# A change to a kernel

A Trainium2 kernel in Tile. Each change is traced through the code before it is run; then its result is given, and at the end why.

## The inputs

From the reference program:

~~~python
D_MODEL = 1024
BATCH = 1
SEQ = 512
DEPTH = 1
N_MEM = 256
CHUNK = 128
A_GROUPS = 8
A_WIDTH = 1024
A_GROUP_DIM = A_WIDTH // A_GROUPS
B_HEADS = 10
B_WIDTH = 1280
B_HEAD_DIM = B_WIDTH // B_HEADS
CONV_WIDTH = 4
LRU_C = 8.0
C_HEADS = 4
C_HEAD_DIM = 256
C_WIDTH = C_HEADS * C_HEAD_DIM
N_BRANCH = 3
IN_WIDTH = 2 * A_WIDTH + 2 * B_WIDTH + C_WIDTH + N_BRANCH * D_MODEL
SPLIT_POINTS = (A_WIDTH, 2 * A_WIDTH, 2 * A_WIDTH + B_WIDTH, 2 * A_WIDTH + 2 * B_WIDTH,
                2 * A_WIDTH + 2 * B_WIDTH + C_WIDTH)
N_GROUPS = 4
EXPERTS_PER_GROUP = 4
N_EXPERTS = N_GROUPS * EXPERTS_PER_GROUP
TOP_K = 2
D_EXPERT = 256
ALPHA = (2 * DEPTH) ** 0.25
BETA = (8 * DEPTH) ** -0.25
LN_EPS = 1e-5
kernel_name = "hybrid_gmlp_rglru_memattn_hmoe_deepnorm"
_first_inputs = setup_inputs
_narrow_inputs = setup_inputs
~~~

The reference program's inputs, by name, type and shape:

~~~text
x: float32 [1, 512, 1024]
mem: float32 [1, 256, 1024]
ln_in_g: float32 [1024]
ln_in_b: float32 [1024]
ln_mem_g: float32 [1024]
ln_mem_b: float32 [1024]
w_in: float32 [1, 1024, 8704]
b_in: float32 [1, 8704]
ln_v_g: float32 [1, 1024]
ln_v_b: float32 [1, 1024]
w_s: float32 [1, 8, 128, 128]
b_s: float32 [1, 8, 128]
conv_w: float32 [1, 4, 1280]
conv_b: float32 [1, 1280]
w_a: float32 [1, 10, 128, 128]
b_a: float32 [1, 1280]
w_x: float32 [1, 10, 128, 128]
b_x: float32 [1, 1280]
lam: float32 [1, 1280]
w_kv: float32 [1, 1024, 2048]
p_a: float32 [1, 1024, 1024]
p_b: float32 [1, 1280, 1024]
p_c: float32 [1, 1024, 1024]
w_o: float32 [1, 1024, 1024]
b_o: float32 [1, 1024]
ln1_g: float32 [1, 1024]
ln1_b: float32 [1, 1024]
w_rg: float32 [1, 1024, 4]
b_rg: float32 [1, 4]
w_re: float32 [1, 1024, 16]
b_re: float32 [1, 16]
w_up: float32 [1, 16, 1024, 512]
w_down: float32 [1, 16, 256, 1024]
ln2_g: float32 [1, 1024]
ln2_b: float32 [1, 1024]
~~~

## The kernel

This version passes the check below. Parts that the changes do not touch are left out, as marked.

~~~python
import numpy as np
from contextlib import ExitStack
import concourse.bass as bass
import concourse.tile as tile
from concourse import mybir
from concourse.masks import make_identity
from concourse._compat import with_exitstack
F32 = mybir.dt.float32
F32R = mybir.dt.float32r
BF16 = mybir.dt.bfloat16
I32 = mybir.dt.int32
AF = mybir.ActivationFunctionType
ALU = mybir.AluOpType
AX = mybir.AxisListType
P = 128
D = 1024
KD = D // P
T = 512
NT = T // P
# ... lines 20 to 24 left out
E = 16
F = 256
NSTAT = 5
NDYN = E - NSTAT
NSPLIT = 2
SPLIT_AT = (5, 7)
NEXTRA = 7
NCOLX = NDYN + NSPLIT + NEXTRA
NREG = NDYN + NEXTRA + 1
ALPHA = 2.0 ** 0.25
EPS = 1e-5
# ... lines 36 to 39 left out
ROWS = ["ln_in_g", "ln_in_b", "ln_mem_g", "ln_mem_b", "b_v", "b_s",
# ... lines 41 to 46 left out
def trunk(ctx, tc, x, mem, rows, cols, wz, wkv, pac, pb8, pb2, wax, ws, wo, wr, br, we, out):
    nc = tc.nc
    pe, dve, act, pool, sp = nc.tensor, nc.vector, nc.scalar, nc.gpsimd, nc.sync
    const = ctx.enter_context(tc.tile_pool(name="const", bufs=1))
    small = ctx.enter_context(tc.tile_pool(name="small", bufs=3))
    hlp = ctx.enter_context(tc.tile_pool(name="hlp", bufs=5))
    yp = ctx.enter_context(tc.tile_pool(name="yp", bufs=1))
    psm = ctx.enter_context(tc.tile_pool(name="psm", bufs=4, space=bass.MemoryType.PSUM))
    psa = ctx.enter_context(tc.tile_pool(name="psa", bufs=4, space=bass.MemoryType.PSUM))
    dram = ctx.enter_context(tc.tile_pool(name="dram", bufs=1, space=bass.MemoryType.DRAM))
    op_ = ctx.enter_context(tc.tile_pool(name="op", bufs=5))
    rawp = ctx.enter_context(tc.tile_pool(name="rawp", bufs=2))
    xp = ctx.enter_context(tc.tile_pool(name="xp", bufs=4))
    def mmps():
        return psm.tile([P, 512], F32, name="mm")
    def auxps():
        return psa.tile([P, 512], F32, name="aux")
    def bcast(eng, pool_, r, name):
        t = pool_.tile([P, D], F32, name=name)
        i = ROWS.index(r)
        eng.dma_start(t, rows[i:i + 1, :].to_broadcast([P, D]))
        return t
    def split(hi, lo, src):
        act.copy(hi, src)
        dve.tensor_tensor(lo, src, hi.bitcast(F32), op=ALU.subtract)
    def load_raw(src, kt, n):
        raw = rawp.tile([P, 2048], F32, name="raw")
        sp.dma_start(raw[:, :kt * n], src)
        return raw[:, :kt * n].rearrange("p (k n) -> p k n", n=n)
    def split_raw(raw, kt, n, dst=None):
        step = 1024 // n
        parts = []
        for i, k0 in enumerate(range(0, kt, step)):
            ks = min(step, kt - k0)
            t = dst(i) if dst else hlp.tile([P, 2, 1024], F32R, name="hl")
            hi = t[:, 0, :ks * n].rearrange("p (k n) -> p k n", n=n)
            lo = t[:, 1, :ks * n].rearrange("p (k n) -> p k n", n=n)
            split(hi, lo, raw[:, k0:k0 + ks, :])
            parts.append((hi, lo))
        return lambda s, k: parts[k // step][s][:, k % step, :]
    def unit(src, kt, n, dst=None):
        return split_raw(load_raw(src, kt, n), kt, n, dst)
    PASSES = ((0, 0), (0, 1), (1, 0))
    def mm3(ps, a, b, first, last):
        for i, (sa_, sb_) in enumerate(PASSES):
            pe.matmul(ps, lhsT=a(sa_), rhs=b(sb_), start=first and i == 0, stop=last and i == 2)
    def ln_stats(src):
        st = small.tile([P, 2, 6], F32, name="bnst")
        for c in range(2):
            dve.bn_stats(st[:, c, :], src[:, c * 512:(c + 1) * 512])
# ... lines 97 to 108 stand in the diff
                ops.append(lambda: dve.scalar_tensor_tensor(s_[:, 0], z, v, z, op0=ALU.mult, op1=ALU.mult))
            else:
                ops.append(lambda: dve.tensor_tensor(s_[:, 0], z, z, op=ALU.mult))
                ops.append(lambda: dve.tensor_tensor(s_[:, 0], s_[:, 0], v, op=ALU.mult))
            ops.append(lambda c=c: dve.scalar_tensor_tensor(s_[:, 1], s_[:, 0], 10.0 / 3.0 * c * c, s_[:, 0],
                                                            op0=ALU.subtract, op1=ALU.mult))
            ops.append(lambda c=c: dve.scalar_tensor_tensor(z, s_[:, 1], 5.0 * c ** 4, z, op0=ALU.add, op1=ALU.mult))
        return z, ops
    def ln_rstd(mv, n=1):
        z, ops = rstd_ops(mv, n)
        weave(ops)
        return z
    def weave(chain, fill=()):
        done = 0
        for i, f in enumerate(chain):
            f()
            while done * len(chain) < (i + 1) * len(fill):
                fill[done]()
                done += 1
    def ln_begin(dst, src, g):
        mv = ln_stats(src)
        dve.scalar_tensor_tensor(dst, src, mv[:, 0:1], g, op0=ALU.subtract, op1=ALU.mult)
        return mv
    def ln_end(dst, mv, b):
        r = ln_rstd(mv)
        dve.scalar_tensor_tensor(dst, dst, r, b, op0=ALU.mult, op1=ALU.add)
    def layer_norm(dst, src, g, b):
        ln_end(dst, ln_begin(dst, src, g), b)
    ident = const.tile([P, P], F32, name="ident")
    make_identity(nc, ident)
    col = const.tile([P, NCOL], F32, name="col")
    ones = const.tile([P, 1], F32, name="ones")
    pool.memset(ones, 1.0)
    def cc(i):
# ... lines 143 to 149 stand in the diff
        return lambda s: xts[q][:, s, r * T:(r + 1) * T][:, sl]
    def transpose_split(src, dst_hi, dst_lo):
        for g in range(2):
            ps = auxps()
            for j in range(4):
                k = g * 4 + j
                pe.transpose(ps[:, j * P:(j + 1) * P], src[:, k * P:(k + 1) * P], ident)
            for q in range(2):
                pv = ps[:, q * 256:(q + 1) * 256].rearrange("p (k n) -> p k n", n=P)
                split(dst_hi(g * 2 + q), dst_lo(g * 2 + q), pv)
# ... lines 160 to 164 left out
    def ztile(ps, w, c):
        for k in range(KD):
            mm3(ps, lambda s: w(s, k)[:, c * P:(c + 1) * P], xT(k), k == 0, k == KD - 1)
    def o_tiles():
        ts = {}
        def o(s_, k):
            if k // 2 not in ts:
                ts[k // 2] = op_.tile([P, 2, 2, T], F32R, name="o")
# ... lines 173 to 176 left out
    def gates(br_i, d2, pool_, store):
        w = zunit(256)
        for c in range(2):
            j = 2 * d2 + c
            ps = mmps()
            ztile(ps, w, c)
            store[j] = pool_.tile([P, T], F32, name="gate", bufs=8)
            act.activation(store[j], ps, AF.Sigmoid, bias=cc(C_M + br_i * 8 + j))
    def project(br_i, d2, o, nk, punit, gate, mp):
        w = punit(d2)
        for c in range(2):
            ps = mmps()
# ... lines 189 to 194 left out
            else:
                tm = mp.tile([P, T], F32, name="tm", bufs=2)
                dve.tensor_tensor(tm, ps, gate[j], op=ALU.mult)
                dve.tensor_tensor(y[0][:, j, :], y[0][:, j, :], tm, op=ALU.add)
    def merge(br_i, o, nk, punit):
        gate = {}
        with tc.tile_pool(name="mp", bufs=1, reuse_waits="tile", side="right") as mp:
# ... lines 202 to 206 left out
    with ExitStack() as st_a:
        s0 = st_a.enter_context(tc.tile_pool(name="s0", bufs=1, reuse_waits="tile"))
        xts_ = []
        for t in range(NT):
            xts_.append(s0.tile([P, D], F32, name=f"x{t}"))
# ... lines 212 to 217 left out
        def load_w(pool_, name, n=1):
            t_ = pool_.tile([P, 2048], F32, name=name)
# ... lines 220 to 227 left out
        raws = [load_w(op_, "o", 2), load_w(hlp, "hl", 2)]
# ... lines 229 to 243 left out
        def split_w(i, h, eng):
            t_ = (op_ if i < 2 else hlp).tile([P, 2, 2, 512], F32R, name="o" if i < 2 else "hl")
            src = raws[i][:, 2 * h:2 * h + 2, :]
# ... lines 247 to 259 left out
        def vnorm(t):
            mv = ln_stats(v[:, t, :])
# ... lines 262 to 279 left out
        mv = ln_stats(xts_[0])
        rstd, ops = rstd_ops(mv)
        x0h = [slice(c * 256, (c + 1) * 256) for c in range(4)]
        weave(ops, [lambda c=c: dve.scalar_tensor_tensor(xts_[0][:, c], xts_[0][:, c], mv[:, 0:1], gi[:, c],
                                                         op0=ALU.subtract, op1=ALU.mult) for c in x0h])
# ... lines 285 to 359 left out
    with ExitStack() as sc_stack:
        sc = sc_stack.enter_context(tc.tile_pool(name="sc", bufs=1, reuse_waits="tile"))
        memT = sc.tile([P, 2, KD, NM], F32R, name="memT")
        with tc.tile_pool(name="sm", bufs=1, reuse_waits="tile") as sm_:
# ... lines 364 to 374 left out
        for h in range(CH):
# ... lines 376 to 404 left out
            for tp in range(2):
# ... lines 406 to 415 left out
                for t in (2 * tp, 2 * tp + 1):
                    act.activation(pr[:, t, :], ps[:, (t % 2) * NM:(t % 2 + 1) * NM], AF.Exp,
                                   bias=mx[:, t:t + 1], scale=1.0 / 16.0, accum_out=sm[:, t:t + 1])
# ... lines 419 to 421 left out
            pT = sc.tile([P, 2, 2, T], F32R, name="pT")
            for mi in range(2):
                ps = auxps()
                for t in range(NT):
                    pe.transpose(ps[:, t * P:(t + 1) * P], pr[:, t, mi * P:(mi + 1) * P], ident)
                split(pT[:, 0, mi, :], pT[:, 1, mi, :], ps)
            for et in range(2):
                ps = auxps()
# ... lines 430 to 432 left out
                split(oc(0, 2 * h + et), oc(1, 2 * h + et), ps)
# ... lines 434 to 436 left out
    wrg = const.tile([P, KD, 20], F32, name="wrg")
    cv = const.tile([P, 20], F32, name="cv")
    ncw = const.tile([P, 20], F32, name="ncw")
    NC2 = 2 * NT
    iof = const.tile([P, P], F32, name="iof")
    pool.iota(iof, pattern=[[1, P]], base=0, channel_multiplier=0, allow_small_or_imprecise_dtypes=True)
# ... lines 443 to 451 left out
    pool.affine_select(low, one, pattern=[[1, P]], compare_op=ALU.is_gt, fill=0.0, base=0,
                       channel_multiplier=-1)
    thr = const.tile([P, 4, 4], F32, name="thr")
    pool.memset(thr, 0.0)
    pool.affine_select(thr, thr, pattern=[[-1, 4], [1, 4]], compare_op=ALU.is_ge, fill=-1.2e-38, base=0,
                       channel_multiplier=0)
    one16 = const.tile([P, E], F32, name="one16")
    pool.memset(one16, 1.0)
    with tc.tile_pool(name="zp", bufs=1, reuse_waits="tile") as zp:
# ... lines 461 to 467 stand in the diff
        act.dma_start(brt, br.to_broadcast([P, 20]))
        dve.tensor_tensor(wrg, wrt, col[:, C_G1:C_G1 + KD, None].to_broadcast([P, KD, 20]), op=ALU.mult)
        wb = zp.tile([P, KD, 20], F32, name="wb")
        dve.tensor_tensor(wb, wrt, col[:, C_B1:C_B1 + KD, None].to_broadcast([P, KD, 20]), op=ALU.mult)
        ws2 = zp.tile([P, 2, 20], F32, name="ws2")
        for i, w_ in enumerate((wb, wrg)):
            dve.tensor_reduce(ws2[:, i, :], w_.rearrange("p k n -> p n k"), axis=AX.X, op=ALU.add)
        ps = auxps()
        pe.matmul(ps[:, :40], lhsT=ones.to_broadcast([P, P]), rhs=ws2.rearrange("p i n -> p (i n)"), start=True, stop=True)
# ... lines 477 to 479 left out
    lt = small.tile([P, 5, NH], F32, name="lt", bufs=1)
# ... lines 481 to 494 left out
    for i, s in enumerate((-8.0, 4.0)):
# ... lines 496 to 499 left out
    with tc.tile_pool(name="sb", bufs=1, reuse_waits="tile") as sb:
        ob = o_tiles()
        for hp in range(NH // 2):
            wx = zunit(256)
            xb = sb.tile([P, 2, T + 3], F32, name="xb")
            dve.memset(xb[:, :, 0:3], 0.0)
            xc = sb.tile([P, 2, T], F32, name="xc")
            for c in range(2):
                h = 2 * hp + c
                ps = mmps()
                ztile(ps, wx, c)
                act.activation(xb[:, c, 3:], ps, AF.Identity, bias=cc(C_X + h))
                dve.tensor_scalar(xc[:, c, :], xb[:, c, 0:T], cc(C_CW + h), cc(C_CB + h),
# ... lines 513 to 556 left out
    yh = so.tile([P, 2, KD, T], F32R, name="yh")
# ... lines 558 to 564 left out
    for d2 in range(4):
        project(2, d2, ob, NH, p_b, gate_b, mpb)
        for j in (2 * d2, 2 * d2 + 1):
            split(yh[:, 0, j, :], yh[:, 1, j, :], y[0][:, j, :])
    mpb_stack.close()
    def xdst(i):
        return xp.tile([P, 2, 1024], F32R, name="hl")
# ... lines 572 to 574 left out
    raws, regs = {}, {}
    counts = {"up": 0, "dn": 0, "prep": 0}
    def load_unit(key, u):
        if u < 2:
            c = counts["up"]
            counts["up"] += 1
            if c >= 8 and c % 6 == 2 and key < E:
                t = mo.tile([P, 2048], F32, name="rawx")
            else:
                t = op_.tile([P, 2048], F32, name="o")
        else:
            c = counts["dn"]
            counts["dn"] += 1
            if c % 3 == 1 and key < E:
                t = mlate.tile([P, 2048], F32, name="raw3")
            else:
                t = rawp.tile([P, 2048], F32, name="raw")
        if key < NSTAT:
            w = we[E - 1 - key:E - key]
        else:
            if key not in regs:
                src = blk["eid"][0:1, key - NSTAT:key - NSTAT + 1] if key < E else blk["eix"][0:1, key - E:key - E + 1]
                regs[key] = sp.value_load(src, min_val=0, max_val=E - 1)
# ... lines 598 to 610 stand in the diff
        t = wus[key][i]
        src = raws[key, i // 2][:, (i % 2) * 1024:(i % 2 + 1) * 1024]
        (eng or dve).tensor_tensor(t[:, 1, c0:c1], src[:, c0:c1], t[:, 0, c0:c1].bitcast(F32), op=ALU.subtract)
    def prep_half(key, i, lo_eng=None):
        prep_hi(key, i)
        prep_lo(key, i, lo_eng)
    late = ExitStack()
    late.enter_context(tc.manual_schedule())
    for u in range(3):
        load_unit(0, u)
    so2 = so_stack.enter_context(tc.tile_pool(name="so2", bufs=1, reuse_waits="tile"))
    g1 = bcast(sp, so2, "ln1_g", "g1")
    b1 = bcast(sp, so2, "ln1_b", "b1")
    for e in (1, 2):
        for u in range(3):
            load_unit(e, u)
    load_unit(3, 0)
    x1 = yp.tile([P, NT, D], F32, name="y")
    stats, mvs, rstds, routed = {}, {}, {}, {}
    def wo_mm(i, ps, k0, k1):
        n, t = divmod(i, NT)
        for k in range(k0, k1):
            w = wos[2 * n + k // 4]
            mm3(ps, lambda s: yh[:, s, k, t * P:(t + 1) * P], lambda s: w(s, k % 4), k == 0, k == KD - 1)
    def wo_add(i, ps):
        n, t = divmod(i, NT)
        dve.tensor_tensor(x1[:, t, n * 512:(n + 1) * 512], ps, xrs[i], op=ALU.add)
    def wo_stats(i):
        n, t = divmod(i, NT)
        if n == 0:
            stats[t] = small.tile([P, 2, 6], F32, name="bnst1", bufs=4)
        dve.bn_stats(stats[t][:, n, :], x1[:, t, n * 512:(n + 1) * 512])
    def r_tr(i):
        n, t = divmod(i, NT)
        x1T = so.tile([P, 4, P], F32, name="x1T", bufs=1)
        ps = auxps()
        for j in range(4):
            pe.transpose(ps[:, j * P:(j + 1) * P], x1[:, t, (4 * n + j) * P:(4 * n + j + 1) * P], ident)
        act.copy(x1T.rearrange("p k n -> p (k n)"), ps)
        x1Ts[i] = x1T
    def router(i):
        n, t = divmod(i, NT)
        ps = auxps()
        for j in range(4):
            pe.matmul(ps[:, :20], lhsT=x1Ts[i][:, j, :], rhs=wrg[:, 4 * n + j, :], start=j == 0, stop=j == 3)
        if n == 0:
            act.copy(ge[:, t, :], ps[:, :20])
# ... lines 658 to 663 left out
    rt0 = ctx.enter_context(tc.tile_pool(name="rt0", bufs=1, reuse_waits="tile", side="right"))
# ... lines 665 to 675 left out
    def route_ops(t0, t1):
# ... lines 677 to 680 left out
        go, io, r_ = goh[:, t0:t1], ig[:, t0:t1], r2[:, :, t0:t1]
# ... lines 682 to 690 left out
        ops = ranks(gl[:, t0:t1], rg)
# ... lines 692 to 735 left out
    def ln1_act(t, c0):
        nmr = small.tile([P, 1], F32, name="nmr", bufs=2)
        dve.scalar_tensor_tensor(nmr, mvs[t][:, 0:1], -1.0, rstds[t], op0=ALU.mult, op1=ALU.mult)
        hb = x1[:, t, c0:]
        act.activation(hb, hb, AF.Identity, scale=rstds[t], bias=nmr)
# ... lines 741 to 743 left out
    for i in range(2 * NT):
        j = i - 1
        t = j - NT
        ps = mmps()
# ... lines 748 to 761 left out
        elif t == 2:
            ops, r_ = route_ops(0, 2)
# ... lines 764 to 778 left out
        if t == 2:
            rank_mm(0)
            rank_mm(1)
            ops, r_ = route_ops(2, 3)
# ... lines 783 to 802 left out
    ops, rest = route_ops(t, NT)
    weave(ops, center_ops(t, 256, (0,)) + scale_ops(t, 256, (0,)))
    put_x1(sp, t)
    rank_mm(t)
    weave(pos_ops(t, NT))
# ... lines 808 to 812 left out
    em = rt0.tile([P, NT, 4], F32, name="em")
# ... lines 814 to 817 left out
    first = [
# ... lines 819 to 823 left out
        lambda: dve.tensor_tensor(eg, gl, gmx[:, :, None].to_broadcast(s4), op=ALU.subtract),
        lambda: act.activation(eg, eg, AF.Exp),
        rest[3],
        lambda: dve.tensor_tensor(em, ig, r2[:, 1], op=ALU.mult),
        lambda: dve.tensor_tensor(rks, p_rank[:, None, 0:NT * E].to_broadcast([P, 2, NT * E]),
                                  oh.rearrange("p c t e -> p c (t e)"), op=ALU.mult),
        lambda: dve.tensor_reduce(qq, em, axis=AX.X, op=ALU.add),
        lambda: dve.tensor_reduce(rc, rks.rearrange("p c (t e) -> p (c t) e", e=E), axis=AX.X, op=ALU.add),
        lambda: dve.tensor_tensor(qq, qq, m1, op=ALU.subtract),
        lambda: act.activation(qq, qq, AF.Exp),
    ]
    prep_hi(1, 0)
    prep_hi(1, 1)
    weave(first)
    rank_mm(NT)
    so_stack.close()
    rt = ctx.enter_context(tc.tile_pool(name="rt", bufs=1, reuse_waits="tile"))
    mo = ctx.enter_context(tc.tile_pool(name="mo", bufs=1, reuse_waits="tile"))
# ... lines 842 to 853 stand in the diff
        t = rt.tile([P, 128], F32, name="scr", bufs=2)
        n = int(np.prod(shape[1:]))
        names = "abc"[:len(shape) - 1]
        pat = f"p ({' '.join(names)}) -> p {' '.join(names)}"
        return t[:, :n].rearrange(pat, **dict(zip(names[1:], shape[2:])))
# ... lines 859 to 865 stand in the diff
        first = [vals(0)] + [lambda c=c: dve.tensor_scalar(ohp[:, c, :], iof, pos[:, c:c + 1], None, op0=ALU.is_equal)
                             for c in range(NC2)]
        return (ohp, ohv), first, [vals(1), vals(2)]
    def map_mm(ohs, nb, i0, i1):
        ohp, ohv = ohs
        ps_ = auxps()
        for c in range(NC2):
            pe.matmul(ps_[:, :(i1 - i0) * nb], lhsT=ohp[:, c, :], rhs=ohv[:, c, i0:i1].rearrange("p i b -> p (i b)"),
                      start=c == 0, stop=c == NC2 - 1)
        return ps_
    def map_ix(ps_, nb, name):
        ix = rtile([P, nb], "ix_" + name, I32)
        dve.tensor_scalar(ix, ps_[:, :nb], -1.0, None, op0=ALU.add)
        return ix
    def map_gw(pw, nb, name):
        gw = rtile([P, nb], "gw_" + name)
        dve.tensor_copy(gw, pw[:, :nb])
        dve.tensor_tensor(gw, gw, pw[:, nb:2 * nb], op=ALU.add)
        return gw
    NS = NSTAT + NSTAT % 2
    ohm_f = ohm_s[:, :, E - NS:]
    ohs_s, ops, vals_s = map_ops(rc, ohm_f, NS, "s")
# ... lines 888 to 905 stand in the diff
    nx = rtile([P, E], "nx")
    ntot = rtile([P, E], "ntot")
    whi = rtile([P, 2, NT], "whi", F32R)
    def order_experts():
        key = rtile([P, NDYN], "key")
        sq = [P, NDYN, NDYN]
# ... lines 912 to 918 stand in the diff
        eix = rtile([P, NEXTRA + 1], "eix", I32)
        blk.update(eid=eid, eix=eix, tab=tab)
        ops = [
            lambda: dve.tensor_copy(ntot, p_rank[:, NT * E:(NT + 1) * E]),
            lambda: dve.memset(tab[:, 0], -100.0),
            lambda: dve.scalar_tensor_tensor(key, iof[:, :NDYN], 1.0 / 32.0, ntot[:, :NDYN], op0=ALU.mult, op1=ALU.add),
            lambda: dve.tensor_tensor(kd, key[:, None, :].to_broadcast(sq), key[:, :, None].to_broadcast(sq),
                                      op=ALU.is_lt),
            lambda: dve.tensor_reduce(tab[:, 0, :NDYN], kd, axis=AX.X, op=ALU.add),
            lambda: dve.tensor_tensor(kd, tab[:, None, 0, :NDYN].to_broadcast(sq),
                                      iof[:, :NDYN, None].to_broadcast(sq), op=ALU.is_equal),
            lambda: dve.tensor_tensor(kd, kd, iof[:, None, :NDYN].to_broadcast(sq), op=ALU.mult),
# ... lines 931 to 933 left out
        rest = [
            lambda: dve.tensor_scalar(nx, ntot, 128.5, None, op0=ALU.is_gt),
            lambda: dve.scalar_tensor_tensor(tab[:, 1], tab[:, 0], NDYN - NSPLIT - 0.5, nx, op0=ALU.is_gt, op1=ALU.mult),
            lambda: dve.scalar_tensor_tensor(nx, ntot, 256.5, nx, op0=ALU.is_gt, op1=ALU.add),
            lambda: dve.scalar_tensor_tensor(nx, ntot, 384.5, nx, op0=ALU.is_gt, op1=ALU.add),
            lambda: dve.tensor_tensor(nx, nx, tab[:, 1], op=ALU.subtract),
            lambda: dve.tensor_tensor_scan(inc, one16, nx, 0.0, op0=ALU.mult, op1=ALU.add),
            lambda: (le.append(scratch(s7)),
                     dve.tensor_tensor(le[0], inc[:, None, :].to_broadcast(s7), j1[:, :, None].to_broadcast(s7),
                                       op=ALU.is_lt)),
            lambda: dve.tensor_tensor(tab[:, 2], inc, nx, op=ALU.subtract),
            lambda: dve.tensor_reduce(eidf[:, NDYN:NDYN + NEXTRA], le[0], axis=AX.X, op=ALU.add),
            lambda: dve.tensor_copy(eidf[:, NREG - 1:], inc[:, E - 1:E]),
            lambda: dve.tensor_scalar(eix, eidf[:, NDYN:], float(E - 1), None, op0=ALU.min),
        ]
        return ops, rest
    oe_a, oe_b = order_experts()
    weave([
# ... lines 952 to 955 left out
        lambda: dve.tensor_copy(whi, wt),
        lambda: dve.tensor_copy(val[:, 1], whi.bitcast(F32)),
        lambda: dve.tensor_tensor(val[:, 2], wt, whi.bitcast(F32), op=ALU.subtract),
    ] + vals_s + oe_a, [lambda i=i, c=c: prep_lo(1, i, None, c, c + 512) for i in (1, 2) for c in (0, 512)])
    prep_lo(1, 3, pool)
    load_unit(4, 0)
    load_unit(4, 1)
    def transp(key):
        xg = xgi[key]
        srcs = []
        for g in range(2):
            ps = auxps()
            for j in range(4):
                k = 4 * g + j
                pe.transpose(ps[:, j * P:(j + 1) * P], xg[:, k * P:(k + 1) * P], ident)
            srcs.append(ps)
        split_xs(key, srcs)
    def up_mm(key):
        ps = mmps()
        xs, wu = xsm[key], wus[seq[key]]
        for k in range(KD):
            mm3(ps, lambda s: xs[:, s, k, :],
                lambda s: wu[k // 2][:, s, (k % 2) * 512:(k % 2 + 1) * 512], k == 0, k == KD - 1)
        return ps
    def gate_h(ps, gw, b):
        h = mo.tile([P, F], F32, name="h", bufs=2)
        act.activation(h, ps[:, :F], AF.Silu)
        dve.scalar_tensor_tensor(h, h, gw[:, b:b + 1], ps[:, F:], op0=ALU.mult, op1=ALU.mult)
        return h
    def h_tr(h):
        ps = auxps()
# ... lines 987 to 1007 stand in the diff
    seq = [p_ for p_ in order for _ in range(2 if p_ >= E - NSPLIT else 1)]
    at = {p_: i for i, p_ in enumerate(order)}
    nb = len(seq)
    pth = None
    gws = None
    def where(b):
        p_ = seq[b]
        if p_ < NSTAT:
            return ixs, gws, NS - 1 - p_
        second = b > 0 and seq[b - 1] == p_
        return blk["ixx"], blk.get("gwx"), p_ - NSTAT + (NSPLIT if second else 0)
# ... lines 1019 to 1025 stand in the diff
        ohx = rtile(sx, "ohx")
        sels = []
        blk.update(px=px, ohx=ohx)
        def sel_a(i):
            sels.append(scratch([P, NC2, E]))
            dve.tensor_tensor(sels[i], ohm_s, tab[:, i, None, :].to_broadcast([P, NC2, E]), op=ALU.mult)
        def sel_b(i):
            dve.tensor_reduce(t3[:, i], sels[i], axis=AX.X, op=ALU.add)
        ops = [lambda f=f, i=i: f(i) for f, i in ((sel_a, 0), (sel_a, 1), (sel_b, 0), (sel_a, 2), (sel_b, 1), (sel_b, 2))]
        ops += [
            lambda: dve.tensor_scalar(g1_, rc, 127.5, None, op0=ALU.is_gt),
            lambda: dve.scalar_tensor_tensor(fl, rc, 255.5, g1_, op0=ALU.is_gt, op1=ALU.add),
            lambda: dve.scalar_tensor_tensor(t3[:, 0], g1_, float(NSPLIT), t3[:, 0], op0=ALU.mult, op1=ALU.add),
            lambda: dve.scalar_tensor_tensor(fl, rc, 383.5, fl, op0=ALU.is_gt, op1=ALU.add),
            lambda: dve.scalar_tensor_tensor(px, fl, -float(P), rc, op0=ALU.mult, op1=ALU.add),
            lambda: dve.tensor_tensor(fl, fl, t3[:, 1], op=ALU.subtract),
            lambda: dve.scalar_tensor_tensor(t3[:, 2], fl, float(NDYN + NSPLIT - 1), t3[:, 2], op0=ALU.add, op1=ALU.add),
            lambda: dve.tensor_scalar(fl, fl, 0.5, None, op0=ALU.is_gt),
            lambda: dve.tensor_tensor(t3[:, 2], t3[:, 2], t3[:, 0], op=ALU.subtract),
            lambda: dve.tensor_tensor(t3[:, 2], t3[:, 2], fl, op=ALU.mult),
            lambda: dve.tensor_tensor(t3[:, 0], t3[:, 0], t3[:, 2], op=ALU.add),
            lambda: dve.tensor_tensor(ohx, t3[:, 0, :, None].to_broadcast(sx), iof[:, None, :NCOLX].to_broadcast(sx),
# ... lines 1048 to 1106 stand in the diff
            for u in range(3):
                load_unit(key, u)
            b = len(seq) - 1
            col_ = NDYN + NSPLIT + j
            gather(b, blk["ixx"], col_)
# ... lines 1112 to 1151 stand in the diff
    c = np.ascontiguousarray
    w_in, b_in = a["w_in"][0], a["b_in"][0]
    o_u, o_v, o_x, o_g, o_q, o_m = 0, AW, 2 * AW, 2 * AW + BW, 2 * AW + 2 * BW, 2 * AW + 2 * BW + D
    def tiles(w, c0, n):
        return w[:, c0:c0 + n].reshape(-1, P, n).transpose(1, 0, 2).reshape(P, -1)
    def halves(w, c0):
        return [tiles(w[h * 512:(h + 1) * 512], c0, 512) for h in range(2)]
    wz = halves(w_in, o_v) + halves(w_in, o_v + 512)
    wz += [tiles(w_in, o_u + 256 * i, 256) for i in range(4)]
    wz += [tiles(w_in, o_m + 256 * i, 256) for i in range(4)]
    wz += [tiles(w_in, o_q + 256 * i, 256) for i in range(4)]
    wz += [tiles(w_in, o_m + 2 * D + 256 * i, 256) for i in range(4)]
    for i in range(5):
        wz += [tiles(w_in, o_x + 256 * i, 256), tiles(w_in, o_g + 256 * i, 256)]
        if i:
            wz += [tiles(w_in, o_m + D + 256 * (i - 1), 256)]
    w_kv = a["w_kv"][0]
    wkv = []
    for h in range(CH):
        wkv += [tiles(w_kv, 256 * h, 256), tiles(w_kv, D + 256 * h, 256)]
    p_a, p_b, p_c = a["p_a"][0], a["p_b"][0], a["p_c"][0]
    pac = [tiles(p_a, 256 * i, 256) for i in range(4)] + [tiles(p_c, 256 * i, 256) for i in range(4)]
    pb8 = [tiles(p_b[:D], 256 * i, 256) for i in range(4)]
    pb2 = [tiles(p_b[D:], 256 * i, 256) for i in range(4)]
# ... lines 1176 to 1179 left out
    wr = np.concatenate([a["w_rg"][0], a["w_re"][0]], axis=1).reshape(KD, P, 20).transpose(1, 0, 2)
    br = np.concatenate([a["b_rg"][0], a["b_re"][0]])[None]
    up = a["w_up"][0].reshape(E, KD, P, 2 * F).transpose(0, 2, 1, 3).reshape(E, P, -1)
    dn = a["w_down"][0].reshape(E, 2, P, D).transpose(0, 2, 1, 3).reshape(E, P, -1)
    rowv = {"ln_in_g": a["ln_in_g"], "ln_in_b": a["ln_in_b"], "ln_mem_g": a["ln_mem_g"],
            "ln_mem_b": a["ln_mem_b"], "b_v": b_in[o_v:o_v + AW], "b_s": a["b_s"][0].reshape(-1), "b_o": a["b_o"][0],
            "ln1_g": a["ln1_g"][0], "ln1_b": a["ln1_b"][0], "ln2_g": a["ln2_g"][0], "ln2_b": a["ln2_b"][0]}
    bm = b_in[o_m:].reshape(3, D)[[0, 2, 1]].reshape(-1)
    cols = np.concatenate([b_in[:AW], b_in[o_x:o_x + 2 * BW], b_in[o_q:o_q + D], bm,
                           a["conv_b"][0], a["conv_w"][0].reshape(-1), a["b_a"][0], a["b_x"][0],
                           a["lam"][0], a["ln1_b"][0], a["ln_v_g"][0], a["ln_v_b"][0], a["ln1_g"][0]]).reshape(NCOL, P).T
    return {
        "x": c(a["x"][0]), "mem": c(a["mem"][0]), "rows": np.stack([rowv[r] for r in ROWS]),
        "cols": c(cols), "wz": np.stack(wz), "wkv": np.stack(wkv), "pac": np.stack(pac),
        "pb8": np.stack(pb8), "pb2": np.stack(pb2), "wax": c(wax), "ws": c(a["w_s"][0].transpose(2, 0, 1)),
        "wo": np.stack(wo), "wr": c(wr), "br": c(br), "we": c(np.concatenate([up, dn], axis=2)),
    }
_INS = ["x", "mem", "rows", "cols", "wz", "wkv", "pac", "pb8", "pb2", "wax", "ws", "wo", "wr", "br", "we"]
def kernel(**inputs):
# ... lines 1199 to 1203 left out
    for name in _INS:
        a = lay[name]
        arrays[f"in_{name}_dram"] = a
        args.append(nc.dram_tensor(f"in_{name}_dram", a.shape, mybir.dt.from_np(a.dtype),
                                   kind="ExternalInput").ap())
    args.append(nc.dram_tensor("out_0_dram", (T, D), F32, kind="ExternalOutput").ap())
# ... lines 1210 to 1213 left out
~~~

## The check

Each version is built for the chip and then run in the instruction-level simulator with its race detector on. The run must end, and the outputs must be finite and agree with the reference within bounds. A version can fail by a data race, a semaphore race, a deadlock, NaN or inf, wrong values, a read of memory that it has not written, or a refusal by the build. The simulator fills memory that was never written with NaN and refuses most reads of bytes that still belong to an earlier tile. Tile gives a tile its slot at its first write; tiles of one tag take their slots in the order in which the code first writes them, while other ready work may be reordered; a deadlock over slots is found when the kernel is built.

## Change 1, to the kernel above

~~~diff
--- before.py
+++ after.py
@@ -97,12 +97,13 @@
         mv = small.tile([P, 2], F32, name="bnmv")
         dve.bn_aggr(mv, st)
         return mv
-    def rstd_ops(mv, n=1):
+    def rstd_ops(mv, n=1, ss=None):
         v = small.tile([P, n], F32, name=f"lnv{n}", bufs=3 if n == 1 else 1)
         zi = small.tile([P, n], I32, name=f"lnr{n}", bufs=3 if n == 1 else 1)
         z = zi.bitcast(F32)
         s_ = small.tile([P, 2, n], F32, name=f"lnt{n}", bufs=3 if n == 1 else 1)
-        ops = [lambda: dve.tensor_scalar(v, mv[:, 1] if n > 1 else mv[:, 1:2], EPS, None, op0=ALU.add),
+        ops = [lambda: dve.tensor_scalar(v, mv[:, 1] if n > 1 else mv[:, 1:2], EPS, None, op0=ALU.add)
+               if ss is None else dve.tensor_scalar(v, ss, 1.0 / D, EPS, op0=ALU.mult, op1=ALU.add),
                lambda: dve.tensor_scalar(zi, v.bitcast(I32), -0.5, MAGIC, op0=ALU.mult, op1=ALU.add)]
         for c in (RS0, RS1):
             if n == 1:
@@ -143,7 +144,7 @@
         return col[:, i:i + 1]
     xr_d = dram.tile([T, D], F32, name="xr_d")
     x1_d = dram.tile([T, D], F32, name="x1_d")
-    acc_d = dram.tile([T, D], F32, name="acc_d")
+    acc_d = [dram.tile([T, D], F32, name=f"acc{i}_d") for i in range(2)]
     xts = [xp.tile([P, 2, 1024], F32R, name="hl") for _ in range(4)]
     def xT(k, sl=slice(0, T)):
         q, r = divmod(k, 2)
@@ -461,7 +462,8 @@
         zero = zp.tile([P, D], F32, name="zero")
         pool.memset(zero, 0.0)
         for t in range(NT):
-            pool.dma_start(acc_d[t * P:(t + 1) * P, :], zero)
+            for a_ in acc_d:
+                pool.dma_start(a_[t * P:(t + 1) * P, :], zero)
         wrt = zp.tile([P, KD, 20], F32, name="wrt")
         act.dma_start(wrt, wr)
         brt = zp.tile([P, 20], F32, name="brt")
@@ -598,13 +600,13 @@
             w = we[bass.ds(regs[key], 1)]
         sp.dma_start(t, w.rearrange("o p n -> p (o n)")[:, u * 2048:(u + 1) * 2048])
         raws[key, u] = t
-    wus = {}
+    wus, pools = {}, {}
     def prep_hi(key, i):
         if i == 0:
             counts["prep"] += 1
             wus[key] = []
-        pl = xp if counts["prep"] % 2 else hlp
-        t = pl.tile([P, 2, 1024], F32R, name="hl")
+            pools[key] = xp if counts["prep"] % 2 and key < E else hlp
+        t = pools[key].tile([P, 2, 1024], F32R, name="hl")
         act.copy(t[:, 0], raws[key, i // 2][:, (i % 2) * 1024:(i % 2 + 1) * 1024])
         wus[key].append(t)
     def prep_lo(key, i, eng=None, c0=0, c1=1024):
@@ -842,12 +844,12 @@
     def rtile(shape, name, dt=F32):
         return rt.tile(shape, dt, name=name)
     def split_xs(key, srcs):
-        xs = mo.tile([P, 2, KD, P], F32R, name="xs", bufs=2)
+        xs = mo.tile([P, 2, KD, P], F32R, name="xs", bufs=1)
         xsm[key] = xs
         for g, src in enumerate(srcs):
             split(xs[:, 0, 4 * g:4 * g + 4, :], xs[:, 1, 4 * g:4 * g + 4, :], src.rearrange("p (k n) -> p k n", n=P))
     xsm = {}
-    xgs = [mo.tile([P, D], F32, name=f"xg{i}") for i in range(2)]
+    xgs = [mo.tile([P, D], F32, name=f"xg{i}") for i in range(3)]
     prep_lo(1, 0, pool)
     load_unit(3, 1)
     def scratch(shape):
@@ -859,7 +861,7 @@
     ohm_s = oh.rearrange("p c t e -> p (c t) e")
     def map_ops(pos, ohm, nb, name):
         ohv = rtile([P, NC2, 3, nb], "ohv_" + name, F32R)
-        ohp = mo.tile([P, NC2, P], F32R, name="yb", bufs=2)
+        ohp = mo.tile([P, NC2, P], F32R, name="yb", bufs=3)
         vs = [val[:, i].rearrange("p c t -> p (c t)")[:, :, None].to_broadcast([P, NC2, nb]) for i in range(3)]
         def vals(i):
             return lambda: dve.tensor_tensor(ohv[:, :, i, :], ohm, vs[i], op=ALU.mult)
@@ -888,18 +890,20 @@
     weave(ops)
     ps = map_mm(ohs_s, NS, 0, 1)
     split_xs(0, pick_ps)
+    act.activation(em, em, AF.Silu)
     ixs = map_ix(ps, NS, "s")
     ixg = rtile([P, NS], "ixg", I32)
     dve.tensor_scalar(ixg, ixs, 0, None, op0=ALU.max)
     xgi = {}
     def gather(key, ix, b):
-        xg = xgs[len(xgi) % 2]
+        xg = xgs[len(xgi) % 3]
         xgi[key] = xg
         pool.indirect_dma_start(out=xg, out_offset=None, in_=x1_d[:, :],
                                 in_offset=bass.IndirectOffsetOnAxis(ap=ix[:, b:b + 1], axis=0),
                                 bounds_check=T - 1, oob_is_err=False)
     gather(1, ixg, NS - 2)
     gather(2, ixg, NS - 3)
+    gather(3, ixg, NS - 4)
     prep_hi(1, 2)
     prep_hi(1, 3)
     blk = {}
@@ -912,7 +916,7 @@
         kd = scratch(sq)
         tab = rtile([P, 3, E], "tab")
         eidf = rtile([P, NREG], "eidf")
-        inc = rtile([P, E], "inc")
+        inc = ntot
         s7 = [P, NEXTRA, E]
         le = []
         eid = rtile([P, NDYN], "eid", I32)
@@ -987,21 +991,59 @@
         for f in range(2):
             pe.transpose(ps[:, f * P:(f + 1) * P], h[:, f * P:(f + 1) * P], ident)
         return ps
-    def h_ev(ps):
-        hT = mo.tile([P, 2, P], F32, name="hT", bufs=1)
-        dve.tensor_copy(hT, ps[:, :2 * P].rearrange("p (f n) -> p f n", n=P))
+    def h_ev(ps, hT=None):
+        if hT is None:
+            hT = mo.tile([P, 2, 2, P], F32R, name="hT", bufs=1)
+        split(hT[:, 0], hT[:, 1], ps[:, :2 * P].rearrange("p (f n) -> p f n", n=P))
         return hT
-    def down(key, hT, ix, b):
-        yb = mo.tile([P, D], F32, name="yb", bufs=2)
-        dn = raws[seq[key], 2].rearrange("p (k n) -> p k n", n=D)
+    dnh, dnl = {}, {}
+    def dn_half(key, n):
+        return raws[key, 2].rearrange("p (f n) -> p f n", n=D)[:, :, n * 512:(n + 1) * 512]
+    def dn_hi(key, n):
+        if n == 0:
+            dnh[key] = hlp.tile([P, 2, 1024], F32R, name="hl")
+        act.copy(dnh[key][:, :, n * 512:(n + 1) * 512], dn_half(key, n))
+    def dn_lo(key, n, eng, pl):
+        ns = slice(n * 512, (n + 1) * 512)
+        if n == 0:
+            dnl[key] = pl.tile([P, 2, 1024], F32R, name="o" if pl is op_ else "hl")
+        eng.tensor_tensor(dnl[key][:, :, ns], dn_half(key, n), dnh[key][:, :, ns].bitcast(F32), op=ALU.subtract)
+    def down_mm(key, hT, mid=None):
+        p_ = seq[key]
+        pss = []
         for n in range(2):
+            ns = slice(n * 512, (n + 1) * 512)
+            dn = (dnh[p_][:, :, ns], dnl[p_][:, :, ns])
             ps = mmps()
-            for f in range(2):
-                pe.matmul(ps, lhsT=hT[:, f, :], rhs=dn[:, f, n * 512:(n + 1) * 512], start=f == 0, stop=f == 1)
-            act.copy(yb[:, n * 512:(n + 1) * 512], ps)
-        pool.indirect_dma_start(out=acc_d[:, :], in_=yb, in_offset=None,
+            for i, (sa_, sb_) in enumerate(((0, 0), (1, 0), (0, 1))):
+                for f in range(2):
+                    pe.matmul(ps, lhsT=hT[:, sa_, f, :], rhs=dn[sb_][:, f, :], start=i + f == 0, stop=i + f == 3)
+            pss.append(ps)
+            if mid and not n:
+                mid()
+        return pss
+    def down_ev(pss):
+        yb = mo.tile([P, D], F32, name="yb", bufs=3)
+        for n in range(2):
+            act.copy(yb[:, n * 512:(n + 1) * 512], pss[n])
+        return yb
+    def scatter(yb, ix, b, i):
+        pool.indirect_dma_start(out=acc_d[i % 2][:, :], in_=yb, in_offset=None,
                                 out_offset=bass.IndirectOffsetOnAxis(ap=ix[:, b:b + 1], axis=0),
                                 bounds_check=T - 1, oob_is_err=False, compute_op=ALU.add)
+    def acc_load(i):
+        for t in range(NT):
+            pool.dma_start(x1[:, t, :], acc_d[i][t * P:(t + 1) * P, :], accum_op=ALU.add)
+    def down_split(pss):
+        ys = xp.tile([P, 2, D], F32R, name="hl")
+        for n in range(2):
+            split(ys[:, 0, n * 512:(n + 1) * 512], ys[:, 1, n * 512:(n + 1) * 512], pss[n])
+        return ys
+    def row_hot(t_, ix, b):
+        ixf = small.tile([P, 1], F32, name="nmr", bufs=2)
+        pool.tensor_copy(ixf, ix[:, b:b + 1])
+        for t in range(NT):
+            pool.tensor_scalar(t_[:, t * P:(t + 1) * P], iof, float(t * P), ixf, op0=ALU.add, op1=ALU.is_equal)
     order = list(range(E - NSPLIT))
     for i, p_ in zip(SPLIT_AT, range(E - 1, E - 1 - NSPLIT, -1)):
         order.insert(i, p_)
@@ -1019,7 +1061,7 @@
     def order_tokens():
         tab = blk["tab"]
         t3 = rtile([P, 3, NC2], "t3")
-        g1_ = rtile([P, NC2], "g1_")
+        g1_ = whi.rearrange("p c t -> p (c t)").bitcast(F32)
         fl = rtile([P, NC2], "fl")
         px = rtile([P, NC2], "px")
         sx = [P, NC2, NCOLX]
@@ -1048,59 +1090,181 @@
                                       op=ALU.is_equal),
         ]
         return ops
+    pdn, ys = {}, []
     for b in range(nb):
         p_ = seq[b]
         nxt = seq[b + 1] if b + 1 < nb else p_
         pu = up_mm(b)
         if b == 0:
+            dn_hi(0, 0)
+            dn_hi(0, 1)
             transp(1)
             pw = map_mm(ohs_s, NS, 1, 3)
             gws = map_gw(pw, NS, "s")
         else:
             hT = h_ev(pth)
         if b == 3:
+            blk["ixx"] = map_ix(pix, NCOLX, "x")
+            gather(5, *where(5)[::2])
+            gather(6, *where(6)[::2])
             weave(vals_x)
             pwx = map_mm(ohs_x, NCOLX, 1, 3)
         if b == 4:
             blk["gwx"] = map_gw(pwx, NCOLX, "x")
         ix, gw, c = where(b)
+        new = [seq[b - 1]] if b and (b == 1 or seq[b - 2] != seq[b - 1]) else []
+        if b == nb - 1:
+            break
+        def dn_prep():
+            for p1 in new:
+                pl = pools[p_] if nxt != p_ else xp if pools[p_] is hlp else hlp
+                for n in range(2):
+                    if b > 1:
+                        dn_hi(p1, n)
+                    dn_lo(p1, n, pool if b < 3 else dve, pl)
+                if at[p1] + 3 < E:
+                    load_unit(order[at[p1] + 3], 2)
+        if b < nb - 3:
+            dn_prep()
+        tail = []
         if b and nxt != p_:
-            for i in range(4):
+            for i in range(3):
                 prep_hi(nxt, i)
+        if 3 < b < nb - 2:
+            yb = down_ev(pdn[b - 2])
+        held = b > 1 and seq[b - 2] == seq[b - 1]
+        if b and nxt != p_:
+            if not held:
+                prep_hi(nxt, 3)
             if b == 1:
                 prep_lo(nxt, 2, pool)
                 prep_lo(nxt, 3, pool)
-                weave(oe_b + order_tokens(),
-                      [lambda i=i, c=c_: prep_lo(nxt, i, None, c, c + 512) for i in range(2) for c_ in (0, 512)])
+                ops = oe_b + order_tokens()
+                weave(ops[:8], [lambda i=i, c=c_: prep_lo(nxt, i, None, c, c + 512) for i in range(2) for c_ in (0, 512)])
+                weave(ops[8:18])
+                tail = ops[18:]
             else:
                 ops = []
                 if b == 2:
                     ohs_x, ops, vals_x = map_ops(blk["px"], blk["ohx"], NCOLX, "x")
-                weave(ops or [lambda: None] * 4, [lambda i=i: prep_lo(nxt, i) for i in range(4)])
-                if b == 2:
-                    blk["ixx"] = map_ix(map_mm(ohs_x, NCOLX, 0, 1), NCOLX, "x")
+                weave(ops[:5] or [lambda: None] * 3, [lambda i=i: prep_lo(nxt, i) for i in range(3)])
+                tail = ops[5:] if held else [lambda: prep_lo(nxt, 3)] + ops[5:]
+        if b >= nb - 3:
+            dn_prep()
         if b and nxt != p_ and at[p_] + 4 < E:
             load_unit(order[at[p_] + 4], 0)
             load_unit(order[at[p_] + 4], 1)
         h = gate_h(pu, gw, c)
         if 0 < b < nb - 1:
             transp(b + 1)
-        if b + 3 < nb:
-            gather(b + 3, *where(b + 3)[::2])
+        weave(tail)
+        if b + 4 < nb and b not in (1, 2):
+            gather(b + 4, *where(b + 4)[::2])
+        if 3 < b < nb - 2:
+            scatter(yb, *where(b - 2)[::2], b - 2)
+        if b == nb - 4:
+            oht = mo.tile([P, 4, T], F32R, name="rawx")
+            row_hot(oht[:, 0], *where(nb - 3)[::2])
+        if b == nb - 3:
+            for i in range(1, 3):
+                row_hot(oht[:, i], *where(nb - 3 + i)[::2])
         if b:
-            down(b - 1, hT, *where(b - 1)[::2])
-            if p_ != seq[b - 1] and at[p_] + 2 < E:
-                load_unit(order[at[p_] + 2], 2)
+            pdn[b - 1] = down_mm(b - 1, hT)
+            if b == nb - 2:
+                ys.append(down_split(pdn[b - 1]))
+            elif b < 3 or b == nb - 3:
+                scatter(down_ev(pdn[b - 1]), *where(b - 1)[::2], b - 1)
         pth = h_tr(h)
+        if held:
+            prep_half(nxt, 3)
+        if b == 2:
+            pix = map_mm(ohs_x, NCOLX, 0, 1)
         if 2 < b < 3 + NT:
             acc_begin(b - 3)
     gb2 = mlate.tile([P, 2048], F32, name="raw3")
     g2, b2 = gb2[:, :D], gb2[:, D:]
-    for t_, r_ in ((g2, "ln2_g"), (b2, "ln2_b")):
-        sp.dma_start(t_, rows[ROWS.index(r_):ROWS.index(r_) + 1, :].to_broadcast([P, D]))
-    down(nb - 1, h_ev(pth), *where(nb - 1)[::2])
+    def load_gb(eng, i):
+        r = ROWS.index("ln2_g") + i
+        eng.dma_start((g2, b2)[i], rows[r:r + 1, :].to_broadcast([P, D]))
+    acc_load((nb + 1) % 2)
+    load_gb(pool, 0)
+    acc_load(nb % 2)
+    load_gb(pool, 1)
+    for n in range(2):
+        dn_hi(seq[b - 1], n)
+        dn_lo(seq[b - 1], n, dve, op_)
+    dn_hi(p_, 0)
+    dn_hi(p_, 1)
+    dn_lo(p_, 0, dve, op_)
+    h = gate_h(pu, gw, c)
+    hTs = [hT]
+    pdn = down_mm(b - 1, hT, lambda: hTs.append(h_ev(h_tr(h), oht[:, 3].rearrange("p (s f n) -> p s f n", s=2, f=2))))
+    dn_lo(p_, 1, dve, op_)
+    ys.append(down_split(pdn))
+    xs_ = [x1[:, t, :] for t in range(NT)]
+    sums = small.tile([P, NT, 4], F32, name="ln2s", bufs=1)
+    junk = mo.tile([P, D], F32, name="yb", bufs=3)
+    zs = xgs + [mo.tile([P, D], F32, name="yb", bufs=3)]
+    cps = {}
+    def combine(t, n, lo, hi):
+        ns = slice(n * 512, (n + 1) * 512)
+        if lo == 0:
+            cps[t, n] = (mmps if n and t else auxps)()
+        for i in range(lo, hi):
+            for k in range(2):
+                pe.matmul(cps[t, n], lhsT=oht[:, i, t * P:(t + 1) * P], rhs=ys[i][:, k, ns],
+                          start=i + k == 0, stop=i + k == 3)
+        if hi == 3:
+            dve.scalar_tensor_tensor(xs_[t][:, ns], cps[t, n], 1.0, xs_[t][:, ns], op0=ALU.mult, op1=ALU.add,
+                                     accum_out=sums[:, t, n:n + 1])
+    def ln2_var(t):
+        nm = sums[:, t, 2:3]
+        dve.tensor_scalar(nm, sums[:, t, 0:1], sums[:, t, 1:2], -1.0 / D, op0=ALU.add, op1=ALU.mult)
+        act.activation(junk, xs_[t], AF.Square, bias=nm, accum_out=sums[:, t, 3:4])
+    def ln2_center(t):
+        dve.scalar_tensor_tensor(zs[t], xs_[t], sums[:, t, 2:3], g2, op0=ALU.add, op1=ALU.mult)
+    def store(t):
+        sp.dma_start(out[t * P:(t + 1) * P, :], zs[t])
+    def add_b2(eng, t, c0, c1):
+        eng.tensor_tensor(zs[t][:, c0:c1], zs[t][:, c0:c1], b2[:, c0:c1], op=ALU.add)
+    pre = ((0, 0), (0, 1), (1, 0))
+    ys.append(down_split(down_mm(b, hTs[1])))
+    for t, n in pre:
+        combine(t, n, 0, 3)
+        if n:
+            ln2_var(0)
+    combine(1, 1, 0, 3)
+    ln2_var(1)
+    def center_ap(t):
+        act.activation(zs[t], xs_[t], AF.Identity, bias=sums[:, t, 2:3])
+        pool.tensor_tensor(zs[t], zs[t], g2, op=ALU.mult)
+    center_ap(0)
+    center_ap(1)
+    combine(2, 0, 0, 3)
+    ra, ops = rstd_ops(None, 2, sums[:, 0:2, 3])
+    rb, opb = rstd_ops(None, 2, sums[:, 2:4, 3])
+    weave(ops, [lambda: (combine(2, 1, 0, 3), ln2_var(2)), lambda: combine(3, 0, 0, 3)])
+    combine(3, 1, 0, 3)
+    ln2_var(3)
+    ln2_center(2)
+    act.mul(zs[1], zs[1], ra[:, 1:2])
+    add_b2(pool, 1, 0, D)
+    dve.scalar_tensor_tensor(zs[0], zs[0], ra[:, 0:1], b2, op0=ALU.mult, op1=ALU.add)
+    store(0)
+    store(1)
+    weave(opb, [lambda: ln2_center(3)])
+    act.mul(zs[3], zs[3], rb[:, 1:2])
+    dve.scalar_tensor_tensor(zs[2], zs[2], rb[:, 0:1], b2, op0=ALU.mult, op1=ALU.add)
+    store(2)
+    add_b2(pool, 3, 0, 384)
+    add_b2(dve, 3, 384, D)
+    store(3)
     n_extra = nc.values_load(blk["eix"][0:1, NEXTRA:], min_val=0, max_val=E - 1)
     with tc.If(n_extra > 0):
+        zero = mo.tile([P, D], F32, name="yb", bufs=3)
+        pool.memset(zero, 0.0)
+        for t in range(NT):
+            pool.dma_start(acc_d[0][t * P:(t + 1) * P, :], zero)
         for j in range(NEXTRA):
             key = E + j
             seq.append(key)
@@ -1112,40 +1276,15 @@
             for i in range(4):
                 prep_half(key, i)
             transp(b)
+            for n in range(2):
+                dn_hi(key, n)
+                dn_lo(key, n, dve, op_)
             h = gate_h(up_mm(b), blk["gwx"], col_)
-            down(b, h_ev(h_tr(h)), blk["ixx"], col_)
-    for t in range(NT):
-        pool.dma_start(x1[:, t, :], acc_d[t * P:(t + 1) * P, :], accum_op=ALU.add)
-    xs_ = [x1[:, t, :] for t in range(NT)]
-    mv = small.tile([P, NT, 2], F32, name="bnmv4", bufs=1)
-    def ln2_stats(t):
-        st = small.tile([P, 2, 6], F32, name="bnst")
-        for c in range(2):
-            dve.bn_stats(st[:, c, :], xs_[t][:, c * 512:(c + 1) * 512])
-        dve.bn_aggr(mv[:, t, :], st)
-    def ln2_center(t):
-        dve.scalar_tensor_tensor(xs_[t], xs_[t], mv[:, t, 0:1], g2, op0=ALU.subtract, op1=ALU.mult)
-    def store(eng, t):
-        eng.dma_start(out[t * P:(t + 1) * P, :], xs_[t])
-    for t in range(2):
-        ln2_stats(t)
-        ln2_center(t)
-    rs = ln_rstd(mv[:, 0:2].rearrange("p t c -> p c t"), 2)
-    for t in range(2):
-        act.mul(xs_[t], xs_[t], rs[:, t:t + 1])
-        pool.tensor_tensor(xs_[t], xs_[t], b2, op=ALU.add)
-        store(sp, t)
-    ln2_stats(2)
-    ln2_center(2)
-    ln2_stats(3)
-    rs = ln_rstd(mv[:, 2:4].rearrange("p t c -> p c t"), 2)
-    act.mul(xs_[2], xs_[2], rs[:, 0:1])
-    ln2_center(3)
-    dve.scalar_tensor_tensor(xs_[3], xs_[3], rs[:, 1:2], b2, op0=ALU.mult, op1=ALU.add)
-    store(act, 3)
-    pool.tensor_tensor(xs_[2][:, :512], xs_[2][:, :512], b2[:, :512], op=ALU.add)
-    dve.tensor_tensor(xs_[2][:, 512:], xs_[2][:, 512:], b2[:, 512:], op=ALU.add)
-    store(sp, 2)
+            scatter(down_ev(down_mm(b, h_ev(h_tr(h)))), blk["ixx"], col_, 0)
+        acc_load(0)
+        for t in range(NT):
+            layer_norm(xs_[t], xs_[t], g2, b2)
+            sp.dma_start(out[t * P:(t + 1) * P, :], xs_[t])
     late.close()
 def _layout(inputs):
     a = {k: np.asarray(v) for k, v in inputs.items()}
~~~

### Trace

1. The diff, in order.
   - `rstd_ops` gains `ss`.
   - `acc_d` becomes two DRAM tiles, both zeroed.
   - `pools[key]` fixes the slot pool per key. Keys of E and above use `hlp`.
   - `xs` goes to 1 buffer, `xg` to 3 tiles, `yb` to 3.
   - `em` gets an in-place Silu, `gather(3)` comes early, `inc = ntot`, and `g1_` reuses `whi`.
   - The down weights are split into `dnh` (`hlp`) and `dnl` (`hlp`, `xp` or `op_`). `hT` becomes F32R hi/lo, and `down` becomes `down_mm`, `down_ev` and `scatter`.
   - The main loop is reordered and breaks at b = nb-1.
   - The last three blocks go through one-hot matmuls (`oht`, tag `rawx`; `ys`, tag `hl`).
   - LN2 is rewritten with `sums` and `zs`. The extra branch zeroes `acc_d[0]`, adds, and stores again.

2. Sequence. `order` is 0,1,2,3,4,15,5,14,6..13. `seq` is 0,1,2,3,4,15,15,5,14,14,6,...,13, so nb = 18. Scatters: b=1 and 2 give blocks 0 and 1, b=4..15 give 2..13, and b=15 also gives 14. `ys` receives 15 at b=16, then 16 and 17 after the loop. Each block is covered once. `oht[:, 0..2]` holds `where(15)`, `where(16)` and `where(17)`, matching `ys[0..2]`.

3. Gather buffers. Keys 1, 2, 3 fill `xgs[0..2]` with clamped `ixg`, so all rows are finite before an index of -1 can leave one untouched. Key 4 goes to `xgs[0]` at b=0, after `transp(1)`. Keys 5 and 6 go to `xgs[1]` and `xgs[2]` at b=3, after `transp(2)` at b=1 and `transp(3)` at b=2. Key 7 goes to `xgs[0]` after `transp(4)`. Key 8 follows `transp(5)` at b=4. `ixx` is made from `pix` at the top of b=3, before `where(5)`. With `xs` at one buffer, `up_mm(b)` always precedes `transp(b+1)` on PE.

4. Do the `hl` slots run out (`hlp` 5, `xp` 4)?
   - b=0: key 1 holds 4 of `hlp` and `dnh[0]` is the fifth.
   - b=1: `dnl[0]` goes to `hlp` after `up_mm(1)`, the last reader of `wus[1]`; key 2 goes to `xp`.
   - b=2: `dnh[1]` plus four of key 3 make 5; `dnl[1]` is in `xp`.
   - b=5: key 15 stays (4) with `dnh[4]`; `dnl[4]` goes to `xp`, since `nxt == p_`.
   - b=6: `dnh[15]` and `dnl[15]` go to `hlp` after `up_mm(6)`.
   - b=7: those two stay for `down_mm(6)`. Three tiles of key 14 make 5, and `held` moves the fourth behind `down_mm(6)`. b=10 is alike.
   - b=16: key 13 (4) plus `dnh[11]` make 5; `dnl[11]` and `ys[0]` go to `xp`.
   - After the loop `ys` takes 3 of 4 in `xp`, and `dnl` uses `op_`.
   - Extra: 4 plus `dnh` make 5.
   No trip demands a slot whose releasing reader sits behind the demand on its own engine.

5. Raw slots at b=7. `load_unit(order[10], ...)` is c=20 (`rawx`, last c=14, already read) and c=21 (`o`). Live `o` tiles are c=15..19, all five, and c=15 is key 14's unit 1. Its last readers, `prep_half(nxt, 3)`, are written later. Is that a cycle? The SP load waits for ACT and DVE. They wait for `down_mm(6)`, which needs `hT`, `dnh[15]` and `dnl[15]`, and none of these needs the c=21 load. The base code already issues such a load: c=5 follows c=0..4 into five slots before any `prep_hi(0, ...)`. So SP only stalls. At b=10, c=25 against c=19 is the same.

6. Down raws. c=3 is loaded in `dn_prep` after both readers of key 0. `raw3` serves c=1,4,7,10,13. c=13 is order[13]=11, read at b=16, ahead of `gb2`'s first write. `oht` is first written at b=14, after the preparation of key 11, whose unit 0 was c=26, the last `rawx`. Its size is 4*512*4 = 8192 bytes, as for the raw tile.

7. PSUM. At b=4 `pdn[2]` holds 2 mm banks and `pu` 1; `down_ev(pdn[2])` frees two before `down_mm(3)`. At b=17, `pu` plus the pair makes 3, and the pair of block 15 has been split already. `pix` spans b=2 to b=3 as one aux bank beside `pth`. `down_mm` starts at i+f=0 and stops at (2,1) only; `combine` does the same with (0,0) and (2,1). Each group has its own bank, so the first-matmul clear stated in the Trainium skill's PSUM page touches no other group.

8. Aliases. `oe_b` has 11 entries; the scan into `inc` (= `ntot`) is the sixth, after the `nx` operations that read `ntot`. The tile `whi` is last read for `val[:, 2]`, before `order_tokens`; its 2*4 entries match NC2 = 8. `em` is reduced into `qq` before the Silu. Cuts 8, 10 and 11 cover all 29 operations. At b=2, `tail` finishes `ohp` before `pix`.

9. Operands. `row_hot` runs on GpSimd from SBUF alone: float index copy, then `(iof + t*P) == ixf`. Index -1 matches nothing, and `ys` is finite. `oht`, `ys`, `hT`, `dnh` and `dnl` are all F32R from engine writes. `hT` for block 17 sits in `oht[:, 3]`, 512 elements, exactly 2*2*128.

10. Two DRAM sums. Does a parity go missing? `acc_load(1)` and `acc_load(0)` follow scatters 13 and 14. Both add into `x1`, and the skill's DMA page requires a semaphore wait between accumulates on the same bytes. `x1` and `acc_d` are tiles, so Tile's tracked accesses supply those waits. `acc_begin` ran at b=3..6.

11. LN2. `nm` is -(s0+s1)/D. Square with bias `nm` gives the sum of squares, and `ss/D + EPS` is the variance term. `ra` and `rb` share single-buffer tags, but `rb` is first written in `weave(opb, ...)`, after both users of `ra`. The lambda's conditional keeps `mv=None` unread. Columns 0..383 and 384..1023 of tile 3 both get `b2`. `junk` and `zs[3]` take two of three `yb` slots. The new `xg` and `yb` tiles add 8 KiB, `xs` gives 8 KiB back, and `hT` adds 1 KiB, so growth is small.

12. Extra branch. `xs_` still holds the pre-norm sums, since centring writes `zs`. `acc_d[0]` is zeroed after it was loaded, then added once. `out` is written twice, so order rests on Tile tracking that DRAM tensor. This matters only if `n_extra > 0`.

13. Weighing. No certain fault was found. The riskiest new access is the c=21 load issued ahead of its slot's last reader at b=7. It is closed by `prep_half(nxt, 3)` depending on no work that needs the c=21 load. Remaining doubts are the total space, the double store, and hidden lines. The forecast is a pass.

Verdict before the run: it passes the check (chance of passing: 79 in 100).

### Result

The version passed the check.

## Why change 1 passed

A near version was refused by the build:

~~~text
ValueError: only gpsimd can initiate dmas that cast (dtypes that differ, or float32r to float32r), but attempted to cast in_=AP(tensor=DRamTensorHandle(name='in_we_dram', shape=VecI64([16, 128, 6144]), dtype=dt.float32r, base_partition=0, manual_sbuf_range=None, manual_base_name=None, donated_from=None), offset=11800576, ap=[[6144, 128], [1, 2048]], const_val=None, runtime_checks=(), dep_tracking_offset=None) to out=AP(tensor=Tile(name='raw_4711', shape=VecI64([128, 2048]), dtype=dt.float32r, base_partition=0, manual_sbuf_range=None, manual_base_name=None, donated_from=None), offset=0, ap=[[2048, 128], [1, 2048]], const_val=None, runtime_checks=(), dep_tracking_offset=None)
[cut]
~~~

From that version to this one (the hunks that bear on the fault; one other is left out):

~~~diff
--- before.py
+++ after.py
@@ -599,17 +599,13 @@
                 regs[key] = sp.value_load(src, min_val=0, max_val=E - 1)
             w = we[bass.ds(regs[key], 1)]
-        src = w.rearrange("o p n -> p (o n)")[:, u * 2048:(u + 1) * 2048]
-        if u < 2:
-            sp.dma_start(t, src)
-        else:
-            sp.dma_start(t.bitcast(F32R), src.bitcast(F32R))
+        sp.dma_start(t, w.rearrange("o p n -> p (o n)")[:, u * 2048:(u + 1) * 2048])
         raws[key, u] = t
-    wus = {}
+    wus, pools = {}, {}
     def prep_hi(key, i):
         if i == 0:
             counts["prep"] += 1
             wus[key] = []
-        pl = xp if counts["prep"] % 2 and key < E else hlp
-        t = pl.tile([P, 2, 1024], F32R, name="hl")
+            pools[key] = xp if counts["prep"] % 2 and key < E else hlp
+        t = pools[key].tile([P, 2, 1024], F32R, name="hl")
         act.copy(t[:, 0], raws[key, i // 2][:, (i % 2) * 1024:(i % 2 + 1) * 1024])
         wus[key].append(t)
@@ -1001,5 +997,5 @@
         split(hT[:, 0], hT[:, 1], ps[:, :2 * P].rearrange("p (f n) -> p f n", n=P))
         return hT
-    dnh = {}
+    dnh, dnl = {}, {}
     def dn_half(key, n):
         return raws[key, 2].rearrange("p (f n) -> p f n", n=D)[:, :, n * 512:(n + 1) * 512]
@@ -1008,7 +1004,9 @@
             dnh[key] = hlp.tile([P, 2, 1024], F32R, name="hl")
         act.copy(dnh[key][:, :, n * 512:(n + 1) * 512], dn_half(key, n))
-    def dn_lo(key, n, eng):
-        src = dn_half(key, n)
-        eng.tensor_tensor(src.bitcast(F32R), src, dnh[key][:, :, n * 512:(n + 1) * 512].bitcast(F32), op=ALU.subtract)
+    def dn_lo(key, n, eng, pl):
+        ns = slice(n * 512, (n + 1) * 512)
+        if n == 0:
+            dnl[key] = pl.tile([P, 2, 1024], F32R, name="o" if pl is op_ else "hl")
+        eng.tensor_tensor(dnl[key][:, :, ns], dn_half(key, n), dnh[key][:, :, ns].bitcast(F32), op=ALU.subtract)
     def down_mm(key, hT, mid=None):
         p_ = seq[key]
@@ -1016,5 +1014,5 @@
         for n in range(2):
             ns = slice(n * 512, (n + 1) * 512)
-            dn = (dnh[p_][:, :, ns], dn_half(p_, n).bitcast(F32R))
+            dn = (dnh[p_][:, :, ns], dnl[p_][:, :, ns])
             ps = mmps()
             for i, (sa_, sb_) in enumerate(((0, 0), (1, 0), (0, 1))):
@@ -1120,8 +1118,11 @@
         def dn_prep():
             for p1 in new:
+                pl = pools[p_] if nxt != p_ else xp if pools[p_] is hlp else hlp
                 for n in range(2):
                     if b > 1:
                         dn_hi(p1, n)
-                    dn_lo(p1, n, pool if b < 3 else dve)
+                    dn_lo(p1, n, pool if b < 3 else dve, pl)
+                if at[p1] + 3 < E:
+                    load_unit(order[at[p1] + 3], 2)
         if b < nb - 3:
             dn_prep()
@@ -1132,6 +1133,8 @@
         if 3 < b < nb - 2:
             yb = down_ev(pdn[b - 2])
+        held = b > 1 and seq[b - 2] == seq[b - 1]
         if b and nxt != p_:
-            prep_hi(nxt, 3)
+            if not held:
+                prep_hi(nxt, 3)
             if b == 1:
                 prep_lo(nxt, 2, pool)
@@ -1146,5 +1149,5 @@
                     ohs_x, ops, vals_x = map_ops(blk["px"], blk["ohx"], NCOLX, "x")
                 weave(ops[:5] or [lambda: None] * 3, [lambda i=i: prep_lo(nxt, i) for i in range(3)])
-                tail = [lambda: prep_lo(nxt, 3)] + ops[5:]
+                tail = ops[5:] if held else [lambda: prep_lo(nxt, 3)] + ops[5:]
         if b >= nb - 3:
             dn_prep()
@@ -1172,7 +1175,7 @@
             elif b < 3 or b == nb - 3:
                 scatter(down_ev(pdn[b - 1]), *where(b - 1)[::2], b - 1)
-            if p_ != seq[b - 1] and at[p_] + 2 < E:
-                load_unit(order[at[p_] + 2], 2)
         pth = h_tr(h)
+        if held:
+            prep_half(nxt, 3)
         if b == 2:
             pix = map_mm(ohs_x, NCOLX, 0, 1)
@@ -1190,12 +1193,12 @@
     for n in range(2):
         dn_hi(seq[b - 1], n)
-        dn_lo(seq[b - 1], n, dve)
+        dn_lo(seq[b - 1], n, dve, op_)
     dn_hi(p_, 0)
     dn_hi(p_, 1)
-    dn_lo(p_, 0, dve)
+    dn_lo(p_, 0, dve, op_)
     h = gate_h(pu, gw, c)
     hTs = [hT]
     pdn = down_mm(b - 1, hT, lambda: hTs.append(h_ev(h_tr(h), oht[:, 3].rearrange("p (s f n) -> p s f n", s=2, f=2))))
-    dn_lo(p_, 1, dve)
+    dn_lo(p_, 1, dve, op_)
     ys.append(down_split(pdn))
     xs_ = [x1[:, t, :] for t in range(NT)]
@@ -1279,5 +1279,5 @@
             for n in range(2):
                 dn_hi(key, n)
-                dn_lo(key, n, dve)
+                dn_lo(key, n, dve, op_)
             h = gate_h(up_mm(b), blk["gwx"], col_)
             scatter(down_ev(down_mm(b, h_ev(h_tr(h)))), blk["ixx"], col_, 0)
~~~

The place most likely to break was the down weights' new F32R operand. In the passing version `load_unit` copies plain F32: `sp.dma_start(t, w.rearrange("o p n -> p (o n)")[:, u * 2048:(u + 1) * 2048])`. The F32R halves are written by engines only: `act.copy(dnh[key]...)` and `eng.tensor_tensor(dnl[key][:, :, ns], dn_half(key, n), ...)`, and `down_mm` reads `(dnh[p_][:, :, ns], dnl[p_][:, :, ns])`.

The near version kept the low half in the raw tile and loaded it with `sp.dma_start(t.bitcast(F32R), src.bitcast(F32R))`. The message refuses that pair. Its offset 11800576 is 15*128*6144 + 4096, expert 15 with u = 2, the first down load (key 0).

The deciding rule is in the message: only gpsimd may start a DMA that casts, and float32r to float32r counts. The Trainium skill's DMA page agrees: a float32r destination always casts, SWDGE only.

The separate `dnl` tile costs slots. Two places in the block loop answer that: `pl` takes the pool whose tiles `up_mm` has finished reading, and `held` delays the fourth tile of the next expert until after `down_mm`. No run shows what would happen without `held` (not run). The near build stopped at the DMA.

On a chip. No chip run of this version is shown, and a pass in the simulator leaves that open.

The trace in hindsight. The forecast was right. Steps 4, 5 and 9 decided it: the `hl` counts (b=7: two tiles of key 15 plus three of key 14 make 5), the c=21 load against c=15, and F32R operands written by engines. Step 9 says the halves come "from engine writes" but never tests the DMA dtype rule that refused the near version, so the named riskiest access is not the one the near run shows. Step 5's order against `prep_hi(0, ...)` rests partly on left-out lines. Steps 10 and 12 lean on Tile's tracking of DRAM accesses. The pass settles space and slots for the build; whether the run took the extra branch with its second store is not shown.

To carry over. When a change turns DMA-loaded weights into F32R matmul operands, check that each load from SP or ACT stays F32 to F32 and that an engine, or a DMA started by gpsimd, writes the F32R tile. If this adds a tile per expert, recount its tag's slots on trips where one expert holds two blocks.
